# A change to a kernel

A Trainium2 kernel in raw Bass. Each change is traced through the code before it is run; then its result is given, and at the end why.

## The inputs

From the reference program:

~~~python
D_MODEL = 1024
BATCH = 1
SEQ = 512
DEPTH = 1
N_BRANCH = 4
BRANCH_WIDTH = D_MODEL // 4
HEAD_DIM = 64
N_HEADS_SB = BRANCH_WIDTH // HEAD_DIM
N_HEADS_FOX = BRANCH_WIDTH // HEAD_DIM
D_CONV_A = BRANCH_WIDTH
D_SB = N_HEADS_SB * HEAD_DIM
D_FOX = N_HEADS_FOX * HEAD_DIM
D_CONF = BRANCH_WIDTH
CONV_A_WIDTH = 3
CONF_WIDTH = 31
Q_BLOCK = 128
D_IN_PROJ = 3 * D_CONV_A + 3 * D_SB + 3 * D_FOX + N_HEADS_FOX + 2 * D_CONF
N_GROUPS = 4
EXPERTS_PER_GROUP = 8
N_EXPERTS = N_GROUPS * EXPERTS_PER_GROUP
TOP_K_IN_GROUP = 2
D_EXPERT = D_MODEL // 4
EPS = 1e-6
kernel_name = "hybrid_gated_mixers_hmoe"
_drawn_inputs = setup_inputs
def setup_inputs(seed: int = 0) -> dict:
    key = jax.random.key(seed)
    ks = jax.random.split(key, 24)
    f32 = jnp.float32
    def nrm(k, shape, fan_in):
        return jax.random.normal(k, shape, f32) * (fan_in ** -0.5)
    def gain(k, shape):
        return 1.0 + 0.02 * jax.random.normal(k, shape, f32)
    def small(k, shape):
        return 0.02 * jax.random.normal(k, shape, f32)
    return {
        "x": jax.random.normal(ks[0], (BATCH, SEQ, D_MODEL), f32),
        "mix_norm_g": gain(ks[1], (DEPTH, D_MODEL)),
        "w_in": nrm(ks[2], (DEPTH, D_MODEL, D_IN_PROJ), D_MODEL),
        "b_forget": jax.random.uniform(ks[3], (DEPTH, N_HEADS_FOX), f32, 1.0, 5.0),
        "conv_a_w": nrm(ks[4], (DEPTH, CONV_A_WIDTH, D_CONV_A), CONV_A_WIDTH),
        "conf_dw_w": nrm(ks[5], (DEPTH, CONF_WIDTH, D_CONF), CONF_WIDTH),
        "conf_dw_b": small(ks[6], (DEPTH, D_CONF)),
        "conf_ln_g": gain(ks[7], (DEPTH, D_CONF)),
        "conf_ln_b": small(ks[8], (DEPTH, D_CONF)),
        "w_branch": nrm(ks[9], (DEPTH, N_BRANCH, BRANCH_WIDTH, D_MODEL), BRANCH_WIDTH),
        "w_gate": nrm(ks[10], (DEPTH, N_BRANCH, D_MODEL, D_MODEL), D_MODEL),
        "b_gate": small(ks[11], (DEPTH, N_BRANCH, D_MODEL)),
        "w_out": nrm(ks[12], (DEPTH, D_MODEL, D_MODEL), D_MODEL),
        "ffn_norm_g": gain(ks[13], (DEPTH, D_MODEL)),
        "w_router_group": nrm(ks[14], (DEPTH, D_MODEL, N_GROUPS), D_MODEL),
        "w_router_expert": nrm(ks[15], (DEPTH, D_MODEL, N_GROUPS, EXPERTS_PER_GROUP), D_MODEL),
        "w_expert_gate": nrm(ks[16], (DEPTH, N_EXPERTS, D_MODEL, D_EXPERT), D_MODEL),
        "w_expert_up": nrm(ks[17], (DEPTH, N_EXPERTS, D_MODEL, D_EXPERT), D_MODEL),
        "w_expert_down": nrm(ks[18], (DEPTH, N_EXPERTS, D_EXPERT, D_MODEL), D_EXPERT),
        "final_norm_g": gain(ks[19], (D_MODEL,)),
    }
def setup_inputs(seed=0):
    import zlib
    import numpy as np
    out = dict(_drawn_inputs(seed))
    spreads = {}
    factors = {'conf_dw_b': 2.875,
     'conf_ln_g': 4.015,
     'conf_ln_b': 11.432,
     'b_gate': 5.959,
     'final_norm_g': 7.978,
     'ffn_norm_g': 3.2}
    for name, (base, spread) in spreads.items():
        noise = np.random.default_rng([zlib.crc32(name.encode()), seed]).standard_normal(out[name].shape)
        drawn = base * np.exp(spread * noise) if base else spread * noise
        out[name] = __import__('jax').numpy.asarray(drawn.astype(out[name].dtype))
    for name, factor in factors.items():
        out[name] = (out[name] * factor).astype(out[name].dtype)
    return out
~~~

## The kernel

This version passes the check below. Parts that the changes do not touch are left out, as marked.

~~~python
from contextlib import ExitStack
import numpy as np
import concourse.bass as bass
from concourse import mybir
from concourse.alu_op_type import AluOpType as ALU
ACT = mybir.ActivationFunctionType
AX = mybir.AxisListType
F32 = mybir.dt.float32
F32R = mybir.dt.float32r
BF16 = mybir.dt.bfloat16
I32 = mybir.dt.int32
class Steps:
    def __init__(self, eng, sem):
        self.eng, self.sem, self.n = eng, sem, 0
    def mark(self, ins):
        ins.then_inc(self.sem, 1)
        self.n += 1
        return self.n
    def done(self, n=None):
        self.eng.wait_ge(self.sem, self.n if n is None else n)
    def link(self, ins):
        self.mark(ins)
        self.done()
def hybrid_trunk(nc, x, mix_norm_g, w_in, b_forget, conv_a_w, conf_dw_w, conf_dw_b, conf_ln_g,
                 conf_ln_b, w_branch, w_gate, b_gate, w_out, ffn_norm_g, w_router_group,
                 w_router_expert, w_expert_gate, w_expert_up, w_expert_down, final_norm_g, out):
    P = 128
    T, D = x.shape[1], x.shape[2]
    NT = T // P
    KC = D // P
    NB = w_branch.shape[1]
    BW = w_branch.shape[2]
# ... lines 33 to 35 left out
    NE = w_expert_gate.shape[1]
    NG = w_router_group.shape[2]
    EG = NE // NG
    FE = w_expert_gate.shape[3]
# ... lines 40 to 49 left out
    UC = 256
# ... lines 51 to 54 left out
    CG = D // UC
# ... lines 56 to 65 left out
    eg_v = w_expert_gate[0].rearrange("e (p c) f -> e p (c f)", c=KC)
    eu_v = w_expert_up[0].rearrange("e (p c) f -> e p (c f)", c=KC)
# ... lines 68 to 74 stand in the diff
            return ExitStack()
        def sb(ctx, name, shape, dt=F32):
            return ctx.enter_context(nc.sbuf_tensor(name, [P] + list(shape), dt))
        def sem(name):
            return main.enter_context(nc.semaphore(name))
        ident = sb(main, "ident", [P])
# ... lines 81 to 86 left out
        strictb = sb(main, "strictb", [P], BF16)
        oneb = sb(main, "oneb", [P], BF16)
        eps = sb(main, "eps", [1])
        stat = sb(main, "stat", [3, NT])
        gmix = sb(main, "gmix", [KC])
        NROW = CA_W + CF_W + 3
# ... lines 93 to 105 stand in the diff
        bg_neg = sb(main, "bg_neg", [NB * KC])
        ff = sb(main, "ff", [4, NT, NH])
        dq = sb(main, "dq", [NT, NH])
# ... lines 109 to 122 left out
        gb_rows = sb(conv, "gb_rows", [P])
# ... lines 124 to 150 left out
        mix.close()
        moe = region()
        x2 = sb(moe, "x2", [NT, D])
# ... lines 154 to 178 stand in the diff
        hid = sb(moe, "hid", [FE])
        hidh = sb(moe, "hidh", [FE // P, P], F32R)
        hidl = sb(moe, "hidl", [FE // P, P], F32R)
# ... lines 182 to 188 stand in the diff
            "xt_psum xt_hi xt_ready raw0 raw1 br0 br1 hi_ready split_ready unit_used "
            "tabs_psum free_p0 free_p1 "
            "ln_in ln_mean ln_cent ln_sq ln_var ln_root ln_norm ln_act y_ready bf_in ff_sum ff_abs ff_ln ff_ready "
            "fbc_ready dc_psum dc_out dq_psum dq_out "
# ... lines 193 to 200 stand in the diff
        raw_full, br_full = [S["raw0"], S["raw1"]], [S["br0"], S["br1"]]
        proj_free = [S["free_p0"], S["free_p1"]]
# ... lines 203 to 209 stand in the diff
            eng.wait_ge(proj_free[n % 2], 2 * (n // 2 + 1))
        STEPS = NH * NT
        NX = 2 * CG
# ... lines 213 to 230 left out
        HPE = 6
        UPE = 3
        block = main.enter_context(nc.Block())
        @block.sync
        def _(sp_e):
            for t in range(NT):
                sp_e.dma_start(xt[:, t, :], x_v[t]).then_inc(x_in[t], 16)
            sp_e.dma_start(gmix[:, :], mix_norm_g[0].rearrange("(p c) -> p c", c=KC)).then_inc(S["g_in"], 16)
            r = 0
            for src, n in ((conv_a_w[0], CA_W), (conf_dw_w[0], CF_W), (conf_dw_b, 1), (conf_ln_g, 1), (conf_ln_b, 1)):
# ... lines 241 to 246 stand in the diff
                if u >= 2:
                    sp_e.wait_ge(S["split_ready"], u - 1)
# ... lines 249 to 256 stand in the diff
                load_unit(GATE0 + k, w_gate_v[g, :, :, cg * UC:(cg + 1) * UC])
                sp_e.dma_start(raw[:, s, KC * UC:UNIT].rearrange("p (j n) -> p j n", j=BJ),
                               w_branch_v[g, :, :, cg * UC:(cg + 1) * UC]).then_inc(br_full[s], 16)
            with sp_e.Fori(1, NB - 1) as g:
                for cg in range(CG):
                    s = (GATE0 + cg) % 2
                    sp_e.wait_ge(S["split_ready"], g * CG + LOOP0 + cg - 1)
                    sp_e.dma_start(raw[:, s, 0:KC * UC].rearrange("p (c n) -> p c n", c=KC),
                                   w_gate_v[bass.ds(g, 1), :, :, cg * UC:(cg + 1) * UC].rearrange("o p c n -> (o p) c n")).then_inc(raw_full[s], 16)
                    sp_e.dma_start(raw[:, s, KC * UC:UNIT].rearrange("p (j n) -> p j n", j=BJ),
                                   w_branch_v[bass.ds(g, 1), :, :, cg * UC:(cg + 1) * UC].rearrange("o p j n -> (o p) j n")).then_inc(br_full[s], 16)
            for t in range(NT):
                sp_e.dma_start(x2[:, t, :], x_v[t]).then_inc(S["x2_in"], 16)
# ... lines 270 to 272 left out
            for n in range(2):
                c = slice(n * KC // 2, (n + 1) * KC // 2)
                sp_e.dma_start(raw[:, s, n * KC // 2 * UC:(n + 1) * KC // 2 * UC].rearrange("p (c n) -> p c n", c=KC // 2),
                               w_out_v[:, c, 0:UC]).then_inc(halves[n], 16)
# ... lines 277 to 283 stand in the diff
                view = src[bass.ds(e, 1)].rearrange("o p n -> (o p) n") if not isinstance(e, int) else src[e]
                sp_e.dma_start(eraw[:, slot, :], view).then_inc(eraw_full[slot], 16)
            def load_step(c, i, q, k):
                w = 2 + UPE * q + k
                load_expert(c * (UPE * NE) + i * (4 * UPE) + w, k, i * 4 + q + (k < 2), w % RS)
# ... lines 289 to 292 left out
            def load_four(c, i, skip=0, last=False):
                for n in range(skip, 4 * UPE):
                    if not (last and n >= 3 * UPE):
                        load_step(c, i, n // UPE, n % UPE)
                if last:
# ... lines 298 to 321 stand in the diff
                        load_expert(c * (UPE * NE) + k, k, 0, k)
                    with sp_e.Fori(0, LOOPS - 1) as i:
                        load_four(c, i)
# ... lines 325 to 337 left out
        def _(pool):
            st = Steps(pool, S["pool_step"])
            def select(t, cols, op, fill_v, base, step, mult, view=None):
                ap = t[:, 0:cols] if view is None else view
                return pool.affine_select(out=ap, in_=ap, compare_op=op, fill=fill_v, base=base,
                                          pattern=[[step, cols]], channel_multiplier=mult)
            for t, v in ((ident, 0.0), (causal, 1.0), (neg_tri, -1.0), (neg_one, -1.0), (avg, 1.0 / BW),
                         (maskb, 0.0), (strictb, 1.0), (oneb, 1.0), (eps, EPS)):
# ... lines 346 to 355 stand in the diff
            st.mark(select(neg_tri, P, ALU.is_ge, 0.0, 0, -1, 1))
            st.mark(select(maskb, P, ALU.is_ge, MASKED, 0, -1, 1))
# ... lines 358 to 360 left out
            pool.sem_inc(S["consts"], 1)
            for n in range(STEPS):
                h, kt, q0 = stick_step(n)
                pool.wait_ge(S["sp_max"], n + 1)
# ... lines 365 to 426 stand in the diff
                    start_pass(c)
# ... lines 428 to 431 left out
        def _(act):
# ... lines 433 to 468 left out
            for u, (name, _, cols) in enumerate(PROJ):
# ... lines 470 to 485 left out
                elif name == "fv":
                    for t in range(NT):
                        ins = act.activation(fv[:, t, :], bank[4 + t][:, 0:BW], ACT.Copy)
# ... lines 489 to 519 left out
            for n in range(STEPS + 1):
                if n < STEPS:
# ... lines 522 to 534 left out
                    act.activation(lg[:, 0:m], lg[:, 0:m], ACT.Exp, bias=small[:, n % 2, 2:3],
                                   accum_out=small[:, n % 2, 3:4]).then_inc(S["l_exp"], 1)
# ... lines 537 to 571 left out
            def gate_hi(g, cg):
# ... lines 573 to 576 left out
                act.activation(wh[:, s, :], raw[:, s, :], ACT.Copy).then_inc(S["hi_ready"], 1)
# ... lines 578 to 583 left out
            act.wait_ge(S["br_ps"], BR0 + 2 * KC)
# ... lines 585 to 600 stand in the diff
            act.activation(rs[:, 5, :], rs[:, 4, :], ACT.Exp).then_inc(S["lg_act"], 1)
            def half_hi(c, i, n):
                unit = n // 2
                act.wait_ge(eraw_full[unit % RS], (c * (UPE * NE // RS) + i * (4 * UPE // RS) + unit // RS + 1) * 16)
                act.wait_ge(S["e_used"], c * (HPE * NE) + i * (4 * HPE) + n + 1)
                act.activation(ewh[:, n % HS, :], eraw[:, unit % RS, n % 2 * HU:(n % 2 + 1) * HU], ACT.Copy).then_inc(S["e_hi"], 1)
            def x_hi(c, i, q):
                E = c * NE + i * 4 + q
                for b in range(2):
                    act.wait_ge(S["xt_ps"], E * 2 + b + 1)
                    if q:
                        done = HPE * (q - 2) + 8 if q > 1 else 4
# ... lines 613 to 623 left out
            def four(c, i, last=False):
                for q in range(4):
                    E = c * NE + i * 4 + q
# ... lines 627 to 641 left out
                    act.wait_ge(S["ye_free"], E + 1)
                    done = HPE * (q + 1) + 4 if not (last and q == 3) else HPE * (q + 1)
                    act.wait_ge(S["e_used"], c * (HPE * NE) + i * (4 * HPE) + (done + HS))
                    for b in range(2):
                        act.activation(ye[:, s, b * T:(b + 1) * T], bank[5 + b][:, :], ACT.Copy).then_inc(S["y_out"], 1)
            act.sem_inc(S["y_out"], 2)
            start_pass(0)
# ... lines 649 to 654 stand in the diff
                    start_pass(c)
# ... lines 656 to 658 left out
            for t in range(NT):
                act.wait_ge(S["comb"], t + 1)
                act.activation(yt[:, t, 0, :], x2[:, t, :], ACT.Square, accum_out=stat[:, 0, t:t + 1]).then_inc(S["sq3"], 1)
# ... lines 662 to 664 left out
        def _(dve):
            st = Steps(dve, S["dve_step"])
            def stt(out_, a, s, b, o0, o1):
                return dve.scalar_tensor_tensor(out=out_, in0=a, scalar=s, in1=b, op0=o0, op1=o1)
# ... lines 669 to 696 left out
            def x_lo_part(k, part):
# ... lines 698 to 700 left out
                ins = lo(wl[:, s, part_of], raw[:, s, part_of], wh[:, s, part_of])
# ... lines 702 to 704 left out
            def conv_taps(count):
                for _ in range(count):
# ... lines 707 to 713 left out
                    else:
                        st.done(st.n - 1)
                        st.mark(stt(sg[:, j, :], win, ch[:, j, CA_W + i:CA_W + i + 1], sg[:, j, :], ALU.mult, ALU.add))
# ... lines 717 to 722 stand in the diff
            for u, (name, _, cols) in enumerate(PROJ):
# ... lines 724 to 832 left out
            def gate_sum(g, cg):
                for m in range(2):
# ... lines 835 to 839 left out
                    dve.tensor_tensor(hsum[:, 2 * cg + m, :], hsum[:, 2 * cg + m, :], gp[:, m, :], ALU.add).then_inc(S["h_add"], 1)
            dve.sem_inc(S["gate_free"], 2)
# ... lines 842 to 845 left out
            for c in range(KC):
# ... lines 847 to 867 stand in the diff
                st.link(dve.tensor_tensor(score, eq, from_last[:, 0:n].unsqueeze(1).to_broadcast([P, NT, n]), ALU.mult))
                st.link(dve.reduce_max(best, score, AX.X))
# ... lines 870 to 872 left out
            dve.tensor_tensor(rg[:, 2, :, :], gl, rs[:, 0, :].unsqueeze(2).to_broadcast([P, NT, NG]), ALU.subtract).then_inc(S["lg_d"], 1)
# ... lines 874 to 881 left out
            dve.tensor_tensor(rs[:, 4, :], rs[:, 3, :], rs[:, 2, :], ALU.subtract).then_inc(S["lg_e"], 1)
            dve.tensor_tensor(rmask[:, :, :], ro[:, 0, :, :], ro[:, 1, :, :], ALU.add).then_inc(S["m_ready"], 1)
            dve.wait_ge(S["lg_act"], 1)
            st.link(dve.reduce_sum(rs[:, 6, :], rg[:, 3, :, :], AX.X))
            st.link(dve.reciprocal(rs[:, 7, :], rs[:, 6, :]))
            dve.wait_ge(S["lg_act"], 2)
            st.link(dve.tensor_scalar(rs[:, 8, :], rs[:, 5, :], 1.0, None, ALU.add))
# ... lines 889 to 905 stand in the diff
                lo(ewl[:, n % HS, :], eraw[:, unit % RS, (n % 2) * HU:(n % 2 + 1) * HU], ewh[:, n % HS, :]).then_inc(S["e_split"], 1)
            def x_lo(E):
                for b in range(2):
                    dve.wait_ge(S["xe_h"], E * 2 + b + 1)
                    lo(xgl[:, 4 * b:4 * b + 4, :], bank[b][:, :].rearrange("p (c s) -> p c s", s=P), xgh[:, 4 * b:4 * b + 4, :]).then_inc(S["xe_l"], 1)
# ... lines 911 to 919 left out
            def four(c, i, last=False):
                for q in range(4):
                    E = c * NE + i * 4 + q
# ... lines 923 to 925 left out
                    dve.tensor_tensor(hid[:, :], act_g[:, :], bank[2 + q % 2][:, FE:2 * FE], ALU.mult).then_inc(S["hid_r"], 1)
# ... lines 927 to 936 left out
            start_pass(0)
# ... lines 938 to 946 stand in the diff
                    four(c, LOOPS - 1, last=True)
            dve.wait_ge(S["g_in"], 48)
            for t in range(NT + 1):
                if t < NT:
                    dve.wait_ge(y_in[t], 16)
                    st.link(stt(x2[:, t, :], yt[:, t, 0, :], cw[:, 0, t:t + 1], x2[:, t, :], ALU.mult, ALU.add))
                    stt(x2[:, t, :], yt[:, t, 1, :], cw[:, 1, t:t + 1], x2[:, t, :], ALU.mult, ALU.add).then_inc(S["comb"], 1)
                if t >= 1:
# ... lines 955 to 957 left out
                    stt(yt[:, u, 0, :], x2[:, u, :], stat[:, 2, u:u + 1], gfin[:, :], ALU.mult, ALU.mult).then_inc(S["fin"], 1)
        @block.tensor
        def _(pe):
# ... lines 961 to 975 left out
            def parameter_rows():
# ... lines 977 to 983 stand in the diff
                last.then_inc(S["dc_psum"], 1)
# ... lines 985 to 1068 left out
            for n in range(STEPS + 1):
                if n < STEPS:
# ... lines 1071 to 1080 left out
                    nc.tensor.matmul(bank[1][:, m - P:m], identb[:, :], maskb[:, :], start=False, stop=True,
                                     skip_group_check=True).then_inc(S["l_psum"], 1)
# ... lines 1083 to 1116 left out
            with pe.Fori(1, NB - 1) as g:
                for cg in range(CG):
# ... lines 1119 to 1122 left out
                    for m in range(2):
# ... lines 1124 to 1130 left out
                            pe.wait_ge(S["fo_split"], NH)
                        last = passes(bank[2 + m][:, :], [(br_w[0][:, j, f], br_w[1][:, j, f],
# ... lines 1133 to 1138 stand in the diff
                pe.wait_ge(S["split_ready"], u + 1)
                if cg >= 2:
                    pe.wait_ge(S["x2_ready"], 2 * (cg - 1))
                wv = [w[:, s, 0:KC * UC].rearrange("p (c n) -> p c n", c=KC) for w in (wh, wl)]
                for t in range(NT):
# ... lines 1144 to 1148 left out
                        continue
                    last = passes(bank[2 * (cg % 2) + t // 2][:, (t % 2) * UC:(t % 2 + 1) * UC],
# ... lines 1151 to 1185 stand in the diff
                    last = nc.tensor.transpose(bank[k // 4][:, (k % 4) * P:(k % 4 + 1) * P],
                                               xg[:, q % XG, :].rearrange("p (n c) -> p c n", c=KC)[:, k, :], ident[:, :])
                    if k % 4 == 3:
                        last.then_inc(S["xt_ps"], 1)
            def product(c, i, n, q, col):
                for half in range(2):
                    pe.wait_ge(S["e_split"], c * (HPE * NE) + i * (4 * HPE) + (n + half + SC + 1))
                    wv = [w[:, (n + half) % HS, :].rearrange("p (c f) -> p c f", f=FE) for w in (ewh, ewl)]
                    passes(bank[2 + q % 2][:, col:col + FE],
# ... lines 1195 to 1200 stand in the diff
                    pe.wait_ge(S["hid_r"], c * NE)
# ... lines 1202 to 1204 left out
            def four(c, i, last=False):
                for q in range(4):
                    E = c * NE + i * 4 + q
# ... lines 1208 to 1213 left out
                    for m in range(FE // P):
                        ins = nc.tensor.transpose(bank[4][:, m * P:(m + 1) * P], hid[:, :].rearrange("p (n m) -> p m n", m=FE // P)[:, m, :], ident[:, :])
# ... lines 1216 to 1223 left out
                    for m in range(FE // P):
                        pe.wait_ge(S["e_split"], c * (HPE * NE) + i * (4 * HPE) + (d + m + SC + 1))
                        for b in range(2):
                            ins = passes(bank[5 + b][:, :], [(hidh[:, m, :], hidl[:, m, :], ewh[:, (d + m) % HS, b * T:(b + 1) * T],
                                                              ewl[:, (d + m) % HS, b * T:(b + 1) * T])], start=m == 0, stop=m == FE // P - 1)
                        ins.then_inc(S["e_used"], 1)
            start_pass(0)
# ... lines 1231 to 1236 stand in the diff
                    start_pass(c)
# ... lines 1238 to 1257 left out
~~~

## The check

Each version is built for the chip and then run in the instruction-level simulator with its race detector on. The run must end, and the outputs must be finite and agree with the reference within bounds. A version can fail by a data race, a semaphore race, a deadlock, NaN or inf, wrong values, a read of memory that it has not written, or a refusal by the build. The simulator fills memory that was never written with NaN and refuses most reads of bytes that still belong to an earlier tile.

## Change 1, to the kernel above

~~~diff
--- before.py
+++ after.py
@@ -68,7 +68,6 @@
     ed_v = w_expert_down[0].rearrange("e (p m) n -> e p (m n)", m=FE // P)
     xn_dram = nc.dram_tensor("xn_dram", (T, D), F32, kind="Internal").ap()
     y_dram = nc.dram_tensor("y_dram", (2 * T, D), F32, kind="Internal").ap()
-    slot_dram = nc.dram_tensor("slot_dram", (NE * T, 1), I32, kind="Internal").ap()
     main = ExitStack()
     with main:
         def region():
@@ -93,13 +92,17 @@
         ch = sb(main, "ch", [BJ, NROW])
         bg = sb(main, "bg", [NB * KC])
         bf = sb(main, "bf", [NH])
-        expert_i = sb(main, "expert_i", [NE])
         from_last = sb(main, "from_last", [NE])
-        val = sb(main, "val", [NT, 2], I32)
-        pos = sb(main, "pos", [NT, 2], I32)
+        UNUSED = 8 * T
+        row_no = sb(main, "row_no", [NT, 2])
+        slot_no = sb(main, "slot_no", [P])
+        wr = sb(main, "wr", [KC, NG + NE])
+        gffn_t = sb(main, "gffn_t", [KC])
+        sq_part = sb(main, "sq_part", [NT, CG])
+        sq_junk = sb(main, "sq_junk", [NT, UC], BF16)
         cw = sb(main, "cw", [2, NT])
-        slots = sb(main, "slots", [NT, NE], I32)
-        toks = sb(main, "toks", [NT, NE], I32)
+        slots = sb(main, "slots", [NE], I32)
+        toks = sb(main, "toks", [NE], I32)
         flag = sb(main, "flag", [1], I32)
         gather_i = sb(main, "gather_i", [4, 1], I32)
         scatter_i = sb(main, "scatter_i", [2, 1], I32)
@@ -154,25 +157,28 @@
         RS = 6
         HS = 8
         HU = KC * FE // 2
-        eraw = sb(moe, "eraw", [RS, 2 * HU])
-        gffn = sb(moe, "gffn", [D])
-        xn2 = sb(moe, "xn2", [NT, D])
         routing = region()
         xt2 = sb(routing, "xt2", [KC, T])
         routing.close()
         XG = 4
         xg = sb(moe, "xg", [XG, D])
-        wr = sb(moe, "wr", [KC, NG + NE])
+        eraw = sb(moe, "eraw", [RS, 2 * HU])
+        gffn = sb(moe, "gffn", [D])
+        xn2 = sb(moe, "xn2", [NT, D])
         rl = sb(moe, "rl", [NT, NG + NE])
         rg = sb(moe, "rg", [6, NT, NG])
         re = sb(moe, "re", [4, NT, NE])
         ro = sb(moe, "ro", [2, NT, NE])
+        rv = sb(moe, "rv", [NT, 2, NE])
         rs = sb(moe, "rs", [14, NT])
-        rposf = sb(moe, "rposf", [NT, 2])
+        rank = sb(moe, "rank", [NT, 2])
         rmask = sb(moe, "rmask", [NT, NE], BF16)
         gfin = sb(moe, "gfin", [D])
         ewh = sb(moe, "ewh", [HS, HU], F32R)
         ewl = sb(moe, "ewl", [HS, HU], F32R)
+        hot_in = region()
+        hot = sb(hot_in, "hot", [NT, 2, P])
+        hot_in.close()
         xgh = sb(moe, "xgh", [KC, P], F32R)
         xgl = sb(moe, "xgl", [KC, P], F32R)
         act_g = sb(moe, "act_g", [FE])
@@ -182,7 +188,6 @@
         ye = sb(moe, "ye", [2, D])
         moe.close()
         yt = eraw[:, :, :].rearrange("p s n -> p (s n)")[:, 0:2 * NT * D].rearrange("p (t j n) -> p t j n", t=NT, j=2)
-        fill = slots
         bank = [main.enter_context(nc.psum_tensor(f"bank{i}", [P, T], F32)) for i in range(8)]
         S = {name: sem(name) for name in (
             "pool_step act_step dve_step consts small_in tabs_ready x0 x1 x2s x3 sq_done root xn_ready "
@@ -193,8 +198,8 @@
             "z_psum sp_min sp_ln sp_max sp_mask acc_done w_exp w_mask o_hi o_split wv_done "
             "l_psum l_max l_bias l_exp l_norm pt_psum pt_out fo_psum fo_hi fo_split "
             "hi_part xg_ps xg_neg xg_min xg_ln xg_max xg_exp xb_ps xg_free gate_ps br_ps gate_free gate_mul h_add h_hi h_split out_ps x2_in x2_ready "
-            "g_in wr_in sq2 root2 xn2_ready xn_out xt2_ps xt2_a xt2_b lg_ps lg_act lg_d lg_e m_ready rank_ps "
-            "pos_ready tab_init tab_w tab_r idx_ready turns gather_col scatter_col gf0 gf1 gf2 gf3 xt_ps xe_h xe_l silu hid_r "
+            "g_in wr_in sq2 root2 xn2_ready xn_out xt2_ps xt2_a xt2_b lg_ps sq2_sum recip2 wr_ready slots_in flag_ready lg_act lg_d lg_e m_ready rank_ps "
+            "hot_ready slot_ps idx_ready xn2_scaled rank_ready turns gather_col scatter_col gf0 gf1 gf2 gf3 xt_ps xe_h xe_l silu hid_r "
             "ht_ps ht_h ht_l y_out ye_free sc0 sc1 er0 er1 er2 er3 er4 er5 e_hi e_split e_used "
             "yp0 yp1 yp2 yp3 comb sq3 root3 fin out_done").split()}
         x_in = [S["x0"], S["x1"], S["x2s"], S["x3"]]
@@ -203,7 +208,7 @@
         eraw_full = [S[f"er{n}"] for n in range(RS)]
         g_full, scattered = [S[f"gf{n}"] for n in range(XG)], [S["sc0"], S["sc1"]]
         y_in = [S[f"yp{n}"] for n in range(NT)]
-        N_SMALL = 16 * 6
+        N_SMALL = 16 * 7
         UNIT_OF = {name: n for n, (name, _, _) in enumerate(PROJ)}
         def evacuated(eng, name):
             n = UNIT_OF[name]
@@ -241,6 +246,7 @@
                 sp_e.dma_start(rows[r:r + n, :], src).then_inc(S["small_in"], 16)
                 r += n
             sp_e.dma_start(gb_rows[0:NB * KC, :], b_gate[0].rearrange("g (c p) -> (g c) p", p=P)).then_inc(S["small_in"], 16)
+            sp_e.dma_start(gb_rows[NB * KC:(NB + 1) * KC, :], ffn_norm_g[0].rearrange("(c p) -> c p", p=P)).then_inc(S["small_in"], 16)
             sp_e.dma_start(bf[:, :], b_forget.to_broadcast([P, NH])).then_inc(S["bf_in"], 16)
             def load_unit(u, src_main, src_branch=None, cols=UC):
                 s = u % 2
@@ -249,8 +255,8 @@
                 sp_e.dma_start(raw[:, s, 0:KC * cols].rearrange("p (c n) -> p c n", c=KC), src_main).then_inc(raw_full[s], 16)
             for u, (_, col, cols) in enumerate(PROJ):
                 load_unit(u, w_in_v[:, :, col:col + cols], cols=cols)
-            sp_e.wait_ge(S["consts"], 1)
-            sp_e.dma_start(slot_dram.rearrange("(p a) o -> p (a o)", p=P), fill[:, :, :].rearrange("p t e -> p (t e)")).then_inc(S["tab_init"], 16)
+            sp_e.dma_start(wr[:, :, 0:NG], w_router_group[0].rearrange("(c p) n -> p c n", p=P)).then_inc(S["wr_in"], 16)
+            sp_e.dma_start(wr[:, :, NG:], w_router_expert[0].rearrange("(c p) g n -> p c (g n)", p=P)).then_inc(S["wr_in"], 16)
             for k in range(NX):
                 g, cg = x_unit(k)
                 s = (GATE0 + k) % 2
@@ -277,7 +283,6 @@
             for cg in range(1, CG):
                 load_unit(OUT0 + cg, w_out_v[:, :, cg * UC:(cg + 1) * UC])
             sp_e.wait_ge(S["h_split"], KC)
-            sp_e.dma_start(gffn[:, :], ffn_norm_g.to_broadcast([P, D])).then_inc(S["g_in"], 16)
             def load_expert(w, k, e, slot):
                 sp_e.wait_ge(S["e_split"], 2 * w + 2)
                 src = (eg_v, eu_v, ed_v)[k]
@@ -298,24 +303,22 @@
                     load_last(c)
             for k in range(2):
                 load_expert(k, k, 0, k)
-            AHEAD = RS
+            AHEAD = RS - 1
             for n in range(AHEAD - 2):
                 load_step(0, 0, n // UPE, n % UPE)
             sp_e.wait_ge(S["out_ps"], 2 * CG)
-            sp_e.dma_start(wr[:, :, 0:NG], w_router_group[0].rearrange("(p c) n -> p c n", c=KC)).then_inc(S["wr_in"], 16)
-            sp_e.dma_start(wr[:, :, NG:], w_router_expert[0].rearrange("(p c) g n -> p c (g n)", c=KC)).then_inc(S["wr_in"], 16)
+            sp_e.dma_start(gffn[:, :], ffn_norm_g.to_broadcast([P, D])).then_inc(S["g_in"], 16)
+            load_step(0, 0, (AHEAD - 2) // UPE, (AHEAD - 2) % UPE)
             sp_e.dma_start(gfin[:, :], final_norm_g.rearrange("(o d) -> o d", o=1).to_broadcast([P, D])).then_inc(S["g_in"], 16)
             for t in range(NT):
                 sp_e.wait_ge(S["xn2_ready"], t + 1)
                 sp_e.dma_start(xn_dram[t * P:(t + 1) * P, :], xn2[:, t, :]).then_inc(S["xn_out"], 16)
-            sp_e.wait_ge(S["tab_w"], 16 * 2 * NT)
-            sp_e.dma_start(slots[:, :, :], slot_dram.rearrange("(t p e) o -> p t (e o)", p=P, e=NE)).then_inc(S["tab_r"], 16)
-            load_four(0, 0, AHEAD - 2)
+            load_four(0, 0, AHEAD - 1)
             with sp_e.Fori(1, LOOPS - 1) as i:
                 load_four(0, i)
             load_four(0, LOOPS - 1, last=True)
+            sp_e.wait_ge(S["flag_ready"], 1)
             most = sp_e.value_load(flag[0:1, 0:1], min_val=0, max_val=T)
-            sp_e.wait_ge(S["idx_ready"], 1)
             with sp_e.If(most > P):
                 with sp_e.Fori(1, NT) as c:
                     for k in range(2):
@@ -346,10 +349,10 @@
                 st.mark(pool.memset(t[:], v))
             st.mark(pool.memset(cu[:, :, 0:CF_W - 1], 0.0))
             st.mark(pool.memset(ca[:, :, 0:CA_W - 1], 0.0))
-            st.mark(pool.memset(fill[:, :, :], 8 * T))
-            st.mark(pool.iota(expert_i[:, :], pattern=[[1, NE]], base=0, channel_multiplier=0, allow_small_or_imprecise_dtypes=True))
+            st.mark(pool.iota(slot_no[:, :], pattern=[[1, P]], base=0, channel_multiplier=0, allow_small_or_imprecise_dtypes=True))
             st.mark(pool.iota(from_last[:, :], pattern=[[-1, NE]], base=NE, channel_multiplier=0, allow_small_or_imprecise_dtypes=True))
-            st.mark(pool.iota(val[:, :, :], pattern=[[2 * P, NT], [1, 2]], base=0, channel_multiplier=2))
+            st.mark(pool.iota(row_no[:, :, :], pattern=[[2 * P, NT], [1, 2]], base=-UNUSED, channel_multiplier=2,
+                              allow_small_or_imprecise_dtypes=True))
             st.done()
             st.mark(select(ident, P, ALU.not_equal, 1.0, 0, -1, 1))
             st.mark(select(causal, T, ALU.is_ge, 0.0, 0, 1, -1))
@@ -365,62 +368,56 @@
                 select(None, P, ALU.is_gt, 0.0, 0, 1, -1, view=sp[:, kt, q0:q0 + P]).then_inc(S["sp_mask"], 1)
                 pool.wait_ge(S["w_exp"], n + 1)
                 select(None, P, ALU.is_gt, 0.0, 0, 1, -1, view=wts[:, q0:q0 + P]).then_inc(S["w_mask"], 1)
+            pool.wait_ge(S["g_in"], 32)
+            for t in range(NT):
+                pool.wait_ge(S["xn2_scaled"], t + 1)
+                pool.tensor_tensor(xn2[:, t, :], xn2[:, t, :], gffn[:, :], ALU.mult).then_inc(S["xn2_ready"], 1)
             pool.wait_ge(S["lg_ps"], 1)
-            pool.memset(xg[:, :, :], 0.0).then_inc(S["pool_step"], 1)
-            st.n += 1
-            pool.wait_ge(S["tab_init"], 16)
-            pool.wait_ge(S["pos_ready"], 1)
-            for t in range(NT):
-                for j in range(2):
-                    pool.indirect_dma_start(out=slot_dram[:, :], out_offset=bass.IndirectOffsetOnAxis(ap=pos[:, t, j:j + 1], axis=0),
-                                            in_=val[:, t, j:j + 1], in_offset=None, bounds_check=NE * T - 1,
-                                            oob_is_err=False).then_inc(S["tab_w"], 16)
+            st.mark(pool.memset(xg[:, :, :], 0.0))
             pool.wait_ge(S["xn_out"], 16 * NT)
-            pool.wait_ge(S["idx_ready"], 1)
             st.done()
             pool.sem_inc(S["ye_free"], 2)
             last_token = pool.to_reg(T - 1)
             last_row = pool.to_reg(2 * T - 1)
             def turn():
                 pool.sem_inc(S["turns"], 1)
-            def gather(E, q):
+            def gather(E, e, q):
                 s = q % XG
-                pool.tensor_copy(gather_i[:, s, :], toks_f[:, bass.ds(E, 1)]).then_inc(S["gather_col"], 1)
+                pool.tensor_copy(gather_i[:, s, :], toks[:, bass.ds(e, 1)]).then_inc(S["gather_col"], 1)
                 pool.wait_ge(S["gather_col"], E + 1)
                 turn()
                 pool.indirect_dma_start(out=xg[:, s, :], out_offset=None, in_=xn_dram[:, :],
                                         in_offset=bass.IndirectOffsetOnAxis(ap=gather_i[:, s, :], axis=0),
                                         bounds_check=last_token, oob_is_err=False).then_inc(g_full[s], 16)
-            def scatter(E, q):
+            def scatter(E, e, q):
                 s = q % 2
                 pool.wait_ge(S["y_out"], E * 2 + 4)
                 pool.wait_ge(S["consts"], 1)
-                pool.tensor_copy(scatter_i[:, s, :], slots_f[:, bass.ds(E, 1)]).then_inc(S["scatter_col"], 1)
+                pool.tensor_copy(scatter_i[:, s, :], slots[:, bass.ds(e, 1)]).then_inc(S["scatter_col"], 1)
                 pool.wait_ge(S["scatter_col"], E + 1)
                 turn()
                 pool.indirect_dma_start(out=y_dram[:, :], out_offset=bass.IndirectOffsetOnAxis(ap=scatter_i[:, s, :], axis=0),
                                         in_=ye[:, s, :], in_offset=None, bounds_check=last_row,
                                         oob_is_err=False).then_inc(scattered[s], 16)
-            toks_f = toks[:, :, :].rearrange("p t e -> p (t e)")
-            slots_f = slots[:, :, :].rearrange("p t e -> p (t e)")
             def start_pass(c):
+                pool.wait_ge(S["idx_ready"], c + 1)
+                turn()
                 for q in range(3):
-                    if not isinstance(c, int):
-                        pool.wait_ge(S["xt_ps"], c * (2 * NE))
-                    gather(c * NE + q, q)
+                    gather(c * NE + q, q, q)
             def four(c, i, last=False):
                 for q in range(4):
                     E = c * NE + i * 4 + q
                     if not (last and q >= 1):
                         pool.wait_ge(S["xt_ps"], E * 2 + 2)
-                        gather(E + 3, q + 3)
-                    scatter(E, q)
+                        gather(E + 3, i * 4 + q + 3, q + 3)
+                    scatter(E, i * 4 + q, q)
                     pool.wait_ge(scattered[q % 2], (c * (NE // 2) + i * 2 + q // 2 + 1) * 16)
                     pool.sem_inc(S["ye_free"], 1)
             start_pass(0)
             with pool.Fori(0, LOOPS - 1) as i:
                 four(0, i)
             four(0, LOOPS - 1, last=True)
+            pool.wait_ge(S["flag_ready"], 1)
             most = pool.value_load(flag[0:1, 0:1], min_val=0, max_val=T)
             with pool.If(most > P):
                 with pool.Fori(1, NT) as c:
@@ -585,16 +582,29 @@
             for c in range(KC):
                 act.wait_ge(S["h_add"], 2 * KC - (KC - 1 - c))
                 act.activation(xh[:, c, :], hsum[:, c, :], ACT.Copy).then_inc(S["h_hi"], 1)
+            def squares(cg):
+                act.wait_ge(S["x2_ready"], 2 * (cg + 1))
+                if cg:
+                    act.wait_ge(S["sq2"], NT * cg)
+                for t in range(NT):
+                    act.activation(sq_junk[:, t, :], x2[:, t, cg * UC:(cg + 1) * UC], ACT.Square,
+                                   accum_out=sq_part[:, t, cg:cg + 1]).then_inc(S["sq2"], 1)
+            def router_input(cg):
+                c = 2 * cg
+                act.wait_ge(S["xt2_ps"], c + 1)
+                act.activation(xt2[:, c, :], bank[4][:, :], ACT.Copy).then_inc(S["xt2_a"], 1)
+            act.preload_act_table(ACT.Sqrt)
             for cg in range(1, CG):
                 split_hi(OUT0 + cg, KC * UC)
-            act.wait_ge(S["x2_ready"], 2 * CG)
-            for t in range(NT):
-                act.activation(xn2[:, t, :], x2[:, t, :], ACT.Square, accum_out=stat[:, 0, t:t + 1]).then_inc(S["sq2"], 1)
-            act.wait_ge(S["sq2"], NT)
+                squares(cg - 1)
+                router_input(cg - 1)
+            squares(CG - 1)
+            act.wait_ge(S["sq2_sum"], 1)
             act.activation(stat[:, 1, :], stat[:, 0, :], ACT.Sqrt, bias=eps[:, 0:1], scale=1.0 / D).then_inc(S["root2"], 1)
-            for c in range(0, KC, 2):
-                act.wait_ge(S["xt2_ps"], c + 1)
-                act.activation(xt2[:, c, :], bank[4 + c % 4][:, :], ACT.Copy).then_inc(S["xt2_a"], 1)
+            router_input(CG - 1)
+            act.wait_ge(S["recip2"], 1)
+            for t in range(NT):
+                act.activation(xn2[:, t, :], x2[:, t, :], ACT.Copy, scale=stat[:, 2, t:t + 1]).then_inc(S["xn2_scaled"], 1)
             act.wait_ge(S["lg_d"], 1)
             act.activation(rg[:, 3, :, :], rg[:, 2, :, :], ACT.Exp).then_inc(S["lg_act"], 1)
             act.wait_ge(S["lg_e"], 1)
@@ -649,6 +659,7 @@
             with act.Fori(0, LOOPS - 1) as i:
                 four(0, i)
             four(0, LOOPS - 1, last=True)
+            act.wait_ge(S["flag_ready"], 1)
             most = act.value_load(flag[0:1, 0:1], min_val=0, max_val=T)
             with act.If(most > P):
                 with act.Fori(1, NT) as c:
@@ -717,6 +728,7 @@
             split_lo(1, KC * PROJ[1][2])
             dve.wait_ge(S["tabs_psum"], 1)
             st.mark(dve.tensor_copy(ch[:, :, :], bank[0][:, 0:BJ * NROW].rearrange("p (j n) -> p j n", j=BJ)))
+            st.mark(dve.tensor_copy(gffn_t[:, :], bank[0][:, P + NB * KC:P + (NB + 1) * KC]))
             st.mark(dve.tensor_scalar(bg_neg[:, :], bank[0][:, P:P + NB * KC], -1.0, None, ALU.mult))
             dve.tensor_copy(bg[:, :], bank[0][:, P:P + NB * KC]).then_inc(S["tabs_ready"], 1)
             st.done()
@@ -847,21 +859,29 @@
                 dve.wait_ge(S["h_hi"], c + 1)
                 lo(xl[:, c, :], hsum[:, c, :], xh[:, c, :]).then_inc(S["h_split"], 1)
             dve.sem_inc(S["e_split"], SC)
+            dve.wait_ge(S["wr_in"], 32)
+            st.mark(dve.tensor_tensor(wr[:, :, :], wr[:, :, :], gffn_t[:, :].unsqueeze(2).to_broadcast([P, KC, NG + NE]), ALU.mult))
+            st.done()
+            dve.sem_inc(S["wr_ready"], 1)
+            def router_input(cg):
+                c = 2 * cg + 1
+                dve.wait_ge(S["xt2_ps"], c + 1)
+                dve.tensor_copy(xt2[:, c, :], bank[5][:, :]).then_inc(S["xt2_b"], 1)
             for cg in range(CG):
                 if cg >= 1:
                     split_lo(OUT0 + cg, KC * UC)
                     residual(cg - 1)
+                    router_input(cg - 1)
             residual(CG - 1)
+            dve.wait_ge(S["sq2"], NT * CG)
+            dve.reduce_sum(stat[:, 0, :], sq_part[:, :, :], AX.X).then_inc(S["sq2_sum"], 1)
+            router_input(CG - 1)
             dve.wait_ge(S["root2"], 1)
-            st.link(dve.reciprocal(stat[:, 2, :], stat[:, 1, :]))
-            dve.wait_ge(S["g_in"], 48)
-            for t in range(NT):
-                stt(xn2[:, t, :], x2[:, t, :], stat[:, 2, t:t + 1], gffn[:, :], ALU.mult, ALU.mult).then_inc(S["xn2_ready"], 1)
-            for c in range(1, KC, 2):
-                dve.wait_ge(S["xt2_ps"], c + 1)
-                dve.tensor_copy(xt2[:, c, :], bank[4 + c % 4][:, :]).then_inc(S["xt2_b"], 1)
+            dve.reciprocal(stat[:, 2, :], stat[:, 1, :]).then_inc(S["recip2"], 1)
+            dve.wait_ge(S["recip2"], 1)
             dve.wait_ge(S["lg_ps"], 1)
-            st.link(dve.tensor_copy(rl[:, :, :], bank[0][:, 0:NT * (NG + NE)].rearrange("p (t n) -> p t n", t=NT)))
+            st.link(dve.tensor_tensor(rl[:, :, :], bank[6][:, 0:NT * (NG + NE)].rearrange("p (t n) -> p t n", t=NT),
+                                      stat[:, 2, :].unsqueeze(2).to_broadcast([P, NT, NG + NE]), ALU.mult))
             def first_max(src, n, top, eq, score, best, hot):
                 st.link(dve.reduce_max(top, src, AX.X))
                 st.link(dve.tensor_tensor(eq, src, top.unsqueeze(2).to_broadcast([P, NT, n]), ALU.is_equal))
@@ -889,17 +909,24 @@
             st.link(dve.reciprocal(rs[:, 9, :], rs[:, 8, :]))
             st.link(dve.tensor_tensor(cw[:, 0, :], rs[:, 9, :], rs[:, 7, :], ALU.mult))
             st.link(dve.tensor_tensor(cw[:, 1, :], cw[:, 0, :], rs[:, 5, :], ALU.mult))
+            for j in range(2):
+                st.mark(dve.tensor_tensor(rv[:, :, j, :], ro[:, j, :, :], row_no[:, :, j:j + 1].to_broadcast([P, NT, NE]), ALU.mult))
             dve.wait_ge(S["rank_ps"], 1)
-            st.link(stt(re[:, 0, :, :], bank[1][:, 0:NT * NE].rearrange("p (t e) -> p t e", e=NE), float(NE),
-                        expert_i[:, :].unsqueeze(1).to_broadcast([P, NT, NE]), ALU.mult, ALU.add))
             for j in range(2):
-                st.link(dve.tensor_tensor(re[:, 1 + j, :, :], re[:, 0, :, :], ro[:, j, :, :], ALU.mult))
-                st.link(dve.reduce_sum(rposf[:, :, j:j + 1], re[:, 1 + j, :, :], AX.X))
-            st.link(dve.reduce_max(rs[:, 10, 0:1], bank[1][:, NT * NE:(NT + 1) * NE], AX.X))
-            st.link(dve.tensor_copy(flag[:, :], rs[:, 10, 0:1]))
-            dve.tensor_copy(pos[:, :, :], rposf[:, :, :]).then_inc(S["pos_ready"], 1)
-            dve.wait_ge(S["tab_r"], 16)
-            dve.tensor_scalar(toks[:, :, :], slots[:, :, :], 1, None, ALU.arith_shift_right).then_inc(S["idx_ready"], 1)
+                st.link(dve.tensor_tensor(re[:, 1 + j, :, :], bank[7][:, 0:NT * NE].rearrange("p (t e) -> p t e", e=NE), ro[:, j, :, :], ALU.mult))
+                st.link(dve.reduce_sum(rank[:, :, j:j + 1], re[:, 1 + j, :, :], AX.X))
+            def slot_table(n):
+                for t in range(NT):
+                    for j in range(2):
+                        ins = dve.tensor_scalar(hot[:, t, j, :], slot_no[:, :], rank[:, t, j:j + 1], None, ALU.is_equal)
+                ins.then_inc(S["hot_ready"], 1)
+                dve.wait_ge(S["slot_ps"], n)
+                dve.tensor_scalar(slots[:, :], bank[7][:, 256:256 + NE], float(UNUSED), None, ALU.add).then_inc(S["slots_in"], 1)
+                dve.wait_ge(S["slots_in"], n)
+                dve.tensor_scalar(toks[:, :], slots[:, :], 1, None, ALU.arith_shift_right).then_inc(S["idx_ready"], 1)
+            slot_table(1)
+            st.link(dve.reduce_max(rs[:, 10, 0:1], bank[7][:, NT * NE:(NT + 1) * NE], AX.X))
+            dve.tensor_copy(flag[:, :], rs[:, 10, 0:1]).then_inc(S["flag_ready"], 1)
             def half_lo(c, i, n):
                 unit = n // 2
                 dve.wait_ge(S["e_hi"], c * (HPE * NE) + i * (4 * HPE) + n + 1)
@@ -938,9 +965,14 @@
             with dve.Fori(0, LOOPS - 1) as i:
                 four(0, i)
             four(0, LOOPS - 1, last=True)
+            dve.wait_ge(S["flag_ready"], 1)
             most = dve.value_load(flag[0:1, 0:1], min_val=0, max_val=T)
             with dve.If(most > P):
                 with dve.Fori(1, NT) as c:
+                    dve.tensor_scalar(rank[:, :, :], rank[:, :, :], float(-P), None, ALU.add).then_inc(S["rank_ready"], 1)
+                    dve.wait_ge(S["rank_ready"], c)
+                    dve.wait_ge(S["ye_free"], c * NE + 2)
+                    slot_table(c + 1)
                     start_pass(c)
                     with dve.Fori(0, LOOPS - 1) as i:
                         four(c, i)
@@ -977,7 +1009,8 @@
                 pe.wait_ge(S["small_in"], N_SMALL)
                 for j in range(BJ):
                     nc.tensor.transpose(bank[0][:, j * NROW:(j + 1) * NROW], rows[0:NROW, j * P:(j + 1) * P], ident[0:NROW, 0:NROW])
-                nc.tensor.transpose(bank[0][:, P:P + NB * KC], gb_rows[0:NB * KC, :], ident[0:NB * KC, 0:NB * KC]).then_inc(S["tabs_psum"], 1)
+                n = (NB + 1) * KC
+                nc.tensor.transpose(bank[0][:, P:P + n], gb_rows[0:n, :], ident[0:n, 0:n]).then_inc(S["tabs_psum"], 1)
             def cumulative(h, dst):
                 for t in range(NT):
                     last = nc.tensor.matmul(dst[:, t * P:], fbc[:, h, t, :], causal[:, 0:T - t * P], start=t == 0, stop=t == NT - 1)
@@ -1133,6 +1166,24 @@
                                                            yh_f[:, bass.ds(g * (BJ * T) + j * T, T)],
                                                            yl_f[:, bass.ds(g * (BJ * T) + j * T, T)]) for j in range(BJ)])
                         last.then_inc(S["br_ps"], 1)
+            NR = NG + NE
+            def router_part(cg):
+                pe.wait_ge(S["x2_ready"], 2 * (cg + 1))
+                for n in range(2):
+                    c = 2 * cg + n
+                    if cg:
+                        pe.wait_ge(S["xt2_b" if n else "xt2_a"], cg)
+                    for t in range(NT):
+                        last = nc.tensor.transpose(bank[4 + n][:, t * P:(t + 1) * P], x2[:, t, c * P:(c + 1) * P], ident[:, :])
+                    last.then_inc(S["xt2_ps"], 1)
+                for n in range(2):
+                    c = 2 * cg + n
+                    pe.wait_ge(S["xt2_b" if n else "xt2_a"], cg + 1)
+                    for t in range(NT):
+                        last = nc.tensor.matmul(bank[6][:, t * NR:(t + 1) * NR], xt2[:, c, t * P:(t + 1) * P], wr[:, c, :],
+                                                start=c == 0, stop=c == KC - 1, skip_group_check=True)
+                return last
+            pe.wait_ge(S["wr_ready"], 1)
             for cg in range(CG):
                 u = OUT0 + cg
                 s = u % 2
@@ -1151,35 +1202,17 @@
                                   [(xh[:, c, tok], xl[:, c, tok], wv[0][:, c, :], wv[1][:, c, :]) for c in range(KC)])
                     if t % 2:
                         last.then_inc(S["out_ps"], 1)
+                if cg:
+                    router_part(cg - 1)
+            router_part(CG - 1).then_inc(S["lg_ps"], 1)
             pe.sem_inc(S["e_used"], HS)
-            for c in range(KC):
-                if c >= 4:
-                    pe.wait_ge(S["xt2_a"], (c - 4) // 2 + 1)
-                    if c > 4:
-                        pe.wait_ge(S["xt2_b"], (c - 3) // 2)
-                for t in range(NT):
-                    if c == 0:
-                        pe.wait_ge(S["xn2_ready"], t + 1)
-                    last = nc.tensor.transpose(bank[4 + c % 4][:, t * P:(t + 1) * P],
-                                               xn2[:, t, :].rearrange("p (n c) -> p c n", c=KC)[:, c, :], ident[:, :])
-                last.then_inc(S["xt2_ps"], 1)
-            pe.wait_ge(S["wr_in"], 32)
-            pe.wait_ge(S["xt2_a"], KC // 2)
-            pe.wait_ge(S["xt2_b"], KC // 2)
-            pe.wait_ge(S["x2_ready"], 2 * CG)
-            NR = NG + NE
-            for t in range(NT):
-                for c in range(KC):
-                    last = nc.tensor.matmul(bank[0][:, t * NR:(t + 1) * NR], xt2[:, c, t * P:(t + 1) * P], wr[:, c, :], start=c == 0, stop=c == KC - 1)
-            last.then_inc(S["lg_ps"], 1)
             pe.wait_ge(S["m_ready"], 1)
             for t in range(NT):
                 for t2 in range(t + 1):
-                    nc.tensor.matmul(bank[1][:, t * NE:(t + 1) * NE], strictb[:, :] if t2 == t else oneb[:, :], rmask[:, t2, :], start=t2 == 0, stop=t2 == t)
-            for t in range(NT):
-                last = nc.tensor.matmul(bank[1][:, NT * NE:(NT + 1) * NE], oneb[:, :], rmask[:, t, :], start=t == 0, stop=t == NT - 1)
+                    nc.tensor.matmul(bank[7][:, t * NE:(t + 1) * NE], strictb[:, :] if t2 == t else oneb[:, :], rmask[:, t2, :], start=t2 == 0, stop=t2 == t)
+            for t in range(NT):
+                last = nc.tensor.matmul(bank[7][:, NT * NE:(NT + 1) * NE], oneb[:, :], rmask[:, t, :], start=t == 0, stop=t == NT - 1)
             last.then_inc(S["rank_ps"], 1)
-            pe.wait_ge(S["idx_ready"], 1)
             def x_transposes(c, i, q):
                 pe.wait_ge(g_full[q % XG], (c * (NE // XG) + i * (4 // XG) + q // XG + 1) * 16)
                 for k in range(KC):
@@ -1195,6 +1228,10 @@
                            [(xgh[:, 4 * half + k, :], xgl[:, 4 * half + k, :], wv[0][:, k, :], wv[1][:, k, :]) for k in range(4)],
                            start=half == 0, stop=half == 1).then_inc(S["e_used"], 1)
             def start_pass(c):
+                pe.wait_ge(S["hot_ready"], c + 1)
+                for n in range(2 * NT):
+                    last = nc.tensor.matmul(bank[7][:, 256:256 + NE], hot[:, n // 2, n % 2, :], rv[:, n // 2, n % 2, :], start=n == 0, stop=n == 2 * NT - 1)
+                last.then_inc(S["slot_ps"], 1)
                 x_transposes(c, 0, 0)
                 pe.wait_ge(S["xe_l"], c * (2 * NE) + 2)
                 if not isinstance(c, int):
@@ -1231,6 +1268,7 @@
             with pe.Fori(0, LOOPS - 1) as i:
                 four(0, i)
             four(0, LOOPS - 1, last=True)
+            pe.wait_ge(S["flag_ready"], 1)
             most = pe.value_load(flag[0:1, 0:1], min_val=0, max_val=T)
             with pe.If(most > P):
                 with pe.Fori(1, NT) as c:
~~~

### Trace

1. The diff in order.
 - `slot_dram` and its table round trip go.
 - Main SBUF loses `expert_i`, `val`, `pos`. It gains `row_no`, `slot_no`, `wr`, `gffn_t`, `sq_part`, `sq_junk`. `slots` and `toks` shrink to `[NE]`.
 - In moe, `xt2`/`xg` move ahead of `eraw`, `gffn`, `xn2`. `rv` and `rank` are new, and `hot` shares bytes with what follows it.
 - Semaphores change, and `N_SMALL` becomes 16 * 7.
 - SP: an extra `gb_rows` load, early `wr` loads, `AHEAD = RS - 1`, and `gffn` loaded after `out_ps`.
 - Pool: iotas, the `gffn` multiply, gather and scatter columns.
 - ACT: `squares`, `router_input`, scaling of `xn2`.
 - DVE: `wr` scaling, `router_input`, `slot_table`, flag.
 - PE: a wider parameter transpose, `router_part` in banks 4, 5, 6, rank in bank 7, slot matmuls in `start_pass`.

2. Space. Main adds 32+512+1152+32+64+2048 = 3840 bytes and drops 1216 - 256 = 960, so it grows 2880. Moe changes by 1024 - 1152 = -128 (`rank` replaces `rposf`). The total cannot be formed from the printed lines.

3. Does the reordered moe layout hit live mix buffers? From the moe start, `x2` is 0–16 KiB, `xt2` 16–32, `eraw` 32–80. The old `eraw` at 16–64 was loaded after `h_split`, so `xt2` and slots 0–3 sit on bytes already free then. Slot 4 covers 64–72 KiB: old `gffn` covered 64–68 at the same point, while 68–72 was formerly written only after the projection. Slot 5 (72–80) now comes after `wait_ge(S["out_ps"], 2 * CG)`. The mix layout is left out, so 68–72 stays undecided.

4. `xt2` and `xg` share 16 KiB. The Pool memset waits for `lg_ps`, raised by the last router matmul, which is after every `xt2` read. Closed.

5. `hot` is 4*2*128*4 = 4096 bytes, exactly the bytes of `xgh`. PE reads `hot` before `x_transposes(c, 0, 0)`, and ACT writes `xgh` only after `xt_ps`. TensorE matmuls complete in program order, so that reuse is covered.

6. Slot arithmetic. `row_no` is 2*(128t+p)+j-4096. A selected slot sums to that number, and adding 4096 restores the row. An empty slot gives 4096, and its shifted token is 2048. Both exceed the bounds 1023 and 511 and are skipped. For the last gather, i = 7 and q = 0 give column 31, in range.

7. Small inputs: conv rows 5, `gb_rows` twice, so 7 loads; `bf` uses `bf_in`. `N_SMALL` = 112 agrees. The transpose has 40 rows, and columns 160..167 feed `gffn_t`; 128+40 = 168 fits the bank. Chunk c of `wr` now uses rows c*128+p, matching `x2[:, t, c*P:(c+1)*P]` and `"(c p) -> c p"`.

8. Now `g_in`. `gmix` raises it to 16. SP later issues `dma_start(gffn...).then_inc(S["g_in"], 16)`, then `load_step(0, 0, 1, 0)`, then `dma_start(gfin...).then_inc(S["g_in"], 16)`. The earlier code's printed reader of `gffn` waited for 48, the total of all three. Pool now runs `pool.wait_ge(S["g_in"], 32)` and multiplies by `gffn`.

9. Can `gfin` supply part of that 32? Between the two DMAs the only wait is inside `load_expert`: w = 2+3 = 5, so `e_split` >= 12. The value of `SC` is not printed. Likely `SC` alone meets it: DVE adds `SC` to `e_split` after raising `h_split`, and nothing in that depends on `gffn` landing. So both DMAs can be in flight together. The Trainium skill's DMA page says completion is not FIFO per issuing engine, and warns that two in-flight DMAs sharing a semaphore can fill each other's count. 16 from `gmix` plus 16 from `gfin` meets 32 with `gffn` not landed. Pool's wait thus has two possible suppliers, and nothing printed orders them.

10. Does a Pool wait elsewhere exclude it? The next wait is `xn2_scaled`, which follows ACT, DVE and PE work on `x2`; none of these waits for `gffn`. The later `dve.wait_ge(S["g_in"], 48)` is a total and is sound, but it comes too late. The surrounding code gives `x0`..`x3` and `yp0`..`yp3` a semaphore per tile, and `wr_in` is waited at its total of 32. The 32 on `g_in` stands out as a partial count.

11. Router accumulation in bank 6. For c = 0, t runs 0..3, each with `start=c==0`, into columns 36t..36t+35. Each start clears the written bits over the whole 2 KiB bank on all four quadrants, as the PSUM page of the Trainium skill states. After t = 3 only columns 108..143 have their bits set. At c = 1, t = 0 finds its bits clear and overwrites; so do t = 1 and 2. Chunk 0 is lost for 384 of 512 tokens, while t = 3 keeps it. `skip_group_check=True` only silences the group check. Those logits would be sums over 7 of 8 chunks, enough to change some expert choices. This is a second fault, deterministic, visible only in the output comparison.

12. Bank conflicts. The output projection uses banks 0..3 and the router 4..6. `router_part(cg)` rewrites bank 4 or 5 only after `xt2_a`/`xt2_b` reach cg. For rank reads of bank 7, `st.link` completes them before `hot_ready`, and PE writes columns 256..287 only after that. DVE then waits `slot_ps`. No conflict there.

13. The remaining waits. `sq2` reaches 16 = NT*CG before `reduce_sum`. `recip2` orders both the ACT scaling and DVE's own read. `flag_ready` precedes every `value_load`. In `squares`, the wait for NT*cg orders reuse of `sq_junk`. No wait cycle appears: `xt2_ps` for part cg-1 comes after output unit cg, and ACT's split for unit cg is issued before `router_input(cg - 1)`.

14. Weighing. Two faults stand. Bank 6's repeated starts give wrong logits on every schedule but show only at the end. The wait for 32 on `g_in` can be met by either of two unordered DMA increments; a detector that checks ordering meets it during the run, before outputs are compared. Should that detector treat one queue's DMAs as ordered, wrong values would remain. The forecast is a semaphore race on `g_in`, with wrong values as the close second.

Verdict before the run: it fails with a semaphore race (chance of passing: 8 in 100).

### Result

The version failed with a semaphore race.

~~~text
SemaphoreRace: Pool (I-746) waits for semaphore $185 g_in >= 32, which can be met by SP (I-197) (incremented it to 32) and also by SP (I-200) (incremented it to 48): on hardware the wait may pass after either.
~~~

## Trying a fix

Steps 8 to 10 found this fault: Pool (I-746) waits for `g_in` >= 32, and the increments to 32 by SP (I-197) and to 48 by SP (I-200) are the `gffn` and `gfin` loads. Waiting for 48 leaves one meaning; step 11's starts in bank 6 are mended too.

~~~diff
--- before.py
+++ after.py
@@ -369,5 +369,5 @@
                 pool.wait_ge(S["w_exp"], n + 1)
                 select(None, P, ALU.is_gt, 0.0, 0, 1, -1, view=wts[:, q0:q0 + P]).then_inc(S["w_mask"], 1)
-            pool.wait_ge(S["g_in"], 32)
+            pool.wait_ge(S["g_in"], 48)
             for t in range(NT):
                 pool.wait_ge(S["xn2_scaled"], t + 1)
@@ -1182,5 +1182,5 @@
                     for t in range(NT):
                         last = nc.tensor.matmul(bank[6][:, t * NR:(t + 1) * NR], xt2[:, c, t * P:(t + 1) * P], wr[:, c, :],
-                                                start=c == 0, stop=c == KC - 1, skip_group_check=True)
+                                                start=c == 0 and t == 0, stop=c == KC - 1, skip_group_check=True)
                 return last
             pe.wait_ge(S["wr_ready"], 1)
~~~

All three loads on `g_in` make 48, so no subset meets Pool's wait. SP issues `gfin` before it waits for `xn2_ready`, so no cycle appears, provided `SC` is 12, as is likely. In bank 6 only the first matmul clears the written bits; the other tiles overwrite on chunk 0 and add afterwards. The risks left are the space total, bytes 68 to 72 KiB of the moe region, and orderings in left-out lines. A pass is more likely than not. Chance of passing: 72 in 100.

The patched version passed the check.

The run confirms that the wait for 48 removes the race; the patched version was not run on a chip. It gives Pool more order than needed: the multiply by `gffn` now also waits for `gfin`, which Pool does not read, so that overlap is given up. A semaphore for `gffn` alone would keep it. The `start` edit in bank 6 was not run alone and is not proven. That `SC` is 12 remains a guess at a left-out line.

## Why change 1 failed

The rule comes from the Trainium skill's DMA page: completion is not FIFO per issuing engine, and in-flight DMAs that share a semaphore can fill each other's count. Before the change, the printed reader of `gffn` waited for the total, which no subset of the three loads can reach. On a chip Pool could therefore multiply by `gffn` bytes not yet landed and spoil `xn2` (not run).

The trace in hindsight. The deciding steps are 8 and 9, and what they say holds; step 9 rests on the unprinted `SC`. Step 11's fault follows from the PSUM page, but no run shows its wrong values: the first run ended at the race, and the patched version carried both edits. Step 3's doubt about 68–72 KiB and step 2's open space total concern lines that the patch left as they were, and the patched version passed with them.

To carry over. When a change adds a wait for less than the total of a semaphore that several DMAs raise, check whether a later DMA's increments can reach that count before the needed load has landed.
